# A change to a kernel

A Trainium2 kernel in Tile. Each change is traced through the code before it is run; then its result is given, and at the end why.

## The inputs

From the reference program:

~~~python
D_MODEL = 2048
BATCH = 1
SEQ = 256
DEPTH = 2
EPS = 1e-6
D_A = D_MODEL // 2
CONV_WIDTH = 31
D_B = D_MODEL // 2
CHUNK = 128
HEAD_DIM_B = 128
N_HEADS_B = D_B // HEAD_DIM_B
D_IN_AB = 2 * D_A + 2 * D_B
POOL_WINDOWS = (2, 4, 8, 16)
N_POOL_GROUPS = len(POOL_WINDOWS)
D_POOL_GROUP = D_MODEL // N_POOL_GROUPS
D_FF = -(-8 * D_MODEL // (3 * 256)) * 256
N_MOD = 6
N_EVEN = (DEPTH + 1) // 2
N_ODD = DEPTH // 2
kernel_name = "hybrid_conv_gmlp_pool_adaln_trunk"
_first_inputs = setup_inputs
_narrow_inputs = setup_inputs
~~~

The reference program's inputs, by name, type and shape:

~~~text
x: float32 [1, 256, 2048]
c: float32 [1, 2048]
ada_w: float32 [2, 2048, 12288]
ada_b: float32 [2, 12288]
norm_mix_g: float32 [2, 2048]
norm_ffn_g: float32 [2, 2048]
ab_w_in: float32 [1, 2048, 4096]
a_conv_w: float32 [1, 31, 1024]
a_conv_b: float32 [1, 1024]
a_norm_g: float32 [1, 1024]
a_norm_b: float32 [1, 1024]
b_norm_g: float32 [1, 1024]
b_norm_b: float32 [1, 1024]
b_w_s: float32 [1, 8, 128, 128]
b_bias: float32 [1, 8, 128]
ab_w_out: float32 [1, 2048, 2048]
pool_w: float32 [1, 4, 512, 512]
pool_scale: float32 [1, 2048]
ffn_w1: float32 [2, 2048, 5632]
ffn_w3: float32 [2, 2048, 5632]
ffn_w2: float32 [2, 5632, 2048]
final_g: float32 [2048]
~~~

## The kernel

This version passes the check below. Parts that the changes do not touch are left out, as marked.

~~~python
from contextlib import ExitStack
import concourse.bass as bass
import concourse.tile as tile
from concourse import mybir
from concourse.masks import make_identity
from concourse._compat import with_exitstack
F32 = mybir.dt.float32
F32R = mybir.dt.float32r
AF = mybir.ActivationFunctionType
ALU = mybir.AluOpType
PSUM = bass.MemoryType.PSUM
P = 128
D = 2048
KT = D // P
T = 256
NB = T // P
DFF = 5632
DH = D // 2
HT = DH // P
CW = 31
PADA = CW - 1
PADC = 16
EPS = 1e-6
RAW, HL = 12, 4
RATES = 1.28, 0.71, 0.5, 1.0, 1.0
PE2 = False
PE3 = True
FILL = 5
SOON = 100
WINDOWS = (2, 4, 8, 16)
SH1, SC1, G1, SH2, SC2, G2 = range(6)
class Trunk:
    def __init__(self, ctx, tc, ins, out):
        self.ctx, self.tc, self.nc = ctx, tc, tc.nc
        self.i, self.out = ins, out
        self.bg = []
        self.credit = 0.0
        self.late = []
        self.fill = []
        def pool(name, bufs, **kw):
            return ctx.enter_context(tc.tile_pool(name=name, bufs=bufs, **kw))
        self.cpool = pool("const", 1)
        self.xpool = pool("resid", 1)
        self.apool = pool("act", 1)
        self.rawp = pool("raw", RAW)
        self.hip = pool("whi", HL)
        self.lop = pool("wlo", HL)
        self.accp = pool("acc", 1)
        self.gp = pool("gate", 2)
        self.wk = pool("work", 2)
        self.mmp = pool("mmp", 4, space=PSUM)
        self.tpp = pool("tpp", 2, space=PSUM)
        self.adap = pool("adap", 1, space=PSUM)
        self.msp = pool("msp", 1, space=PSUM)
    def consts(self):
        nc, c = self.nc, self.cpool
        i = self.i
        cs = self.wk.tile([KT, P], F32, name="cs", tag="t", bufs=3)
        nc.sync.dma_start(out=cs, in_=i["c"].rearrange("a (k p) -> (a k) p", p=P))
        warm = c.tile([P, 1], F32, name="warm")
        nc.vector.memset(warm, 0.0)
        nc.scalar.activation(warm, warm, AF.Silu)
        self.ident = c.tile([P, P], F32, name="ident")
        make_identity(nc, self.ident)
        self.identr = c.tile([P, P], F32R, name="identr")
        nc.vector.tensor_copy(self.identr, self.ident)
        self.ones = c.tile([P, P], F32, name="ones")
        nc.vector.memset(self.ones, 1.0)
        self.mhalf = c.tile([P, 1], F32, name="mhalf")
        nc.gpsimd.memset(self.mhalf, -0.5)
        self.pick = c.tile([P, 1], F32, name="pick")
        nc.gpsimd.memset(self.pick, 0.0)
        for j in range(4):
            nc.gpsimd.memset(self.pick[32 * j : 32 * j + 1, :], 1.0)
        ps = self.msp.tile([P, 512], F32, name="ps_c", tag="ms")
        nc.tensor.transpose(ps[:, :KT], cs, self.ident[:KT, :KT])
        self.cond = c.tile([P, KT], F32, name="cond")
        nc.scalar.activation(self.cond, ps[:, :KT], AF.Silu)
        stage = self.wk.tile([P, P], F32, name="stage", tag="t", bufs=3)
        nc.vector.memset(stage, 0.0)
        rows = {}
        r = 0
        def put(name, ap, n):
            nonlocal r
            nc.scalar.dma_start(out=stage[r : r + n, :], in_=ap)
            rows[name] = r
            r += n
        put("mix_g", i["norm_mix_g"].rearrange("l (k p) -> (l k) p", p=P), 2 * KT)
        put("ffn_g", i["norm_ffn_g"].rearrange("l (k p) -> (l k) p", p=P), 2 * KT)
        put("conv_b", i["a_conv_b"].rearrange("l (k p) -> (l k) p", p=P), HT)
        put("a_g", i["a_norm_g"].rearrange("l (k p) -> (l k) p", p=P), HT)
        put("a_b", i["a_norm_b"].rearrange("l (k p) -> (l k) p", p=P), HT)
        put("b_bias", i["b_bias"].rearrange("l h t -> (l h) t"), HT)
        ps = self.msp.tile([P, 512], F32, name="ps_c", tag="ms")
        nc.tensor.transpose(ps[:, :P], stage, self.ident)
        cols = c.tile([P, P], F32, name="cols")
        nc.vector.tensor_copy(cols, ps[:, :P])
        self.col = lambda name, k: cols[:, rows[name] + k : rows[name] + k + 1]
        self.cols = lambda name, k, n: cols[:, rows[name] + k : rows[name] + k + n]
        self.adab = c.tile([P, 2, 6 * KT], F32, name="adab")
        for l in range(2):
            st = self.wk.tile([P, P], F32, name="st_b", tag="t", bufs=3)
            nc.scalar.dma_start(out=st[: 6 * KT, :], in_=i["ada_b"][l].rearrange("(k p) -> k p", p=P))
            ps = self.msp.tile([P, 512], F32, name="ps_b", tag="ms")
            nc.tensor.transpose(ps[:, : 6 * KT], st[: 6 * KT, :], self.ident[: 6 * KT, : 6 * KT])
            nc.vector.tensor_copy(self.adab[:, l, :], ps[:, : 6 * KT])
    def bands(self, tiles):
        nc = self.nc
        self.band = {}
        for w, t in zip(WINDOWS, tiles):
            nc.gpsimd.memset(t[:, :3, :], 1.0 / w)
            for n in range(w - 1):
                nc.gpsimd.memset(t[:, 0, n : n + 1], 1.0 / (n + 1))
            for part, off in ((0, 0), (1, P), (2, 0)):
                nc.gpsimd.affine_select(
                    out=t[:, part, :], in_=t[:, part, :], compare_op=ALU.is_ge, fill=0.0,
                    base=w - 1 - off, pattern=[[-1, P]], channel_multiplier=1,
                )
                if part != 1:
                    nc.gpsimd.affine_select(
                        out=t[:, part, :], in_=t[:, part, :], compare_op=ALU.is_ge, fill=0.0,
                        base=0, pattern=[[1, P]], channel_multiplier=-1,
                    )
                    nc.gpsimd.tensor_tensor(t[:, part, :], t[:, part, :], self.ident, op=ALU.subtract)
            self.band[w] = t
            ps = self.msp.tile([P, P], F32, name="ps_bs", tag="ms")
            nc.tensor.matmul(ps, self.ones, t[:, 0, :], start=True, stop=True)
            nc.vector.tensor_copy(t[:, 3, :], ps)
    def load_rows(self, src):
        t = self.wk.tile([P, 512], F32, name="brow", tag="brow", bufs=1)
        self.nc.gpsimd.memset(t, 0.0)
        n = src.shape[0] // 512
        self.nc.sync.dma_start(out=t[0 : 32 * n : 32, :], in_=src.rearrange("(j n) -> j n", n=512))
        return t
    def split(self, raw):
        nc = self.nc
        hi = self.hip.tile([P, 2, 512], F32R, name="hi", tag="hi")
        lo = self.lop.tile([P, 2, 512], F32R, name="lo", tag="lo")
        nc.scalar.copy(hi, raw)
        nc.vector.tensor_tensor(lo, raw, hi.bitcast(F32), op=ALU.subtract)
        for _ in range(FILL):
            self.filler()
        return hi, lo
    def filler(self):
        while self.fill:
            try:
                next(self.fill[0])
                return
            except StopIteration:
                self.fill.pop(0)
    def load(self, w, row0, col0):
        raw = self.rawp.tile([P, 2, 512], F32, name="raw", tag="raw")
        self.nc.sync.dma_start(
            out=raw,
            in_=w[row0 : row0 + 256, col0 : col0 + 512].rearrange("(k p) n -> p k n", p=P),
        )
        return raw
    def load_wide(self, w, row0, col0):
        raw = self.rawp.tile([P, 2, 512], F32, name="raw", tag="raw")
        wide = raw.rearrange("p a n -> p (a n)")
        self.nc.sync.dma_start(out=wide, in_=w[row0 : row0 + P, col0 : col0 + DH])
        return raw, wide
    def unit(self, w, row0, col0, act, ps, first, last, mid=None):
        raws = [self.load(w, row0 + 256 * h, col0) for h in range(2)]
        for h in range(2):
            if h == 1 and mid is not None:
                mid()
            hi, lo = self.split(raws[h])
            for b in range(NB):
                self.products(hi, lo, h, act, b, ps, first)
            for b in range(NB):
                self.products_lo(hi, lo, h, act, b, ps, last)
        self.after_unit()
    def products(self, hi, lo, h, act, b, ps, first):
        nc = self.nc
        for k in range(2):
            kk = 2 * h + k
            nc.tensor.matmul(ps[b], act[b][0][:, kk, :], hi[:, k, :], start=first and kk == 0, stop=False)
            nc.tensor.matmul(ps[b], act[b][1][:, kk, :], hi[:, k, :], start=False, stop=False)
    def products_lo(self, hi, lo, h, act, b, ps, last):
        for k in range(2):
            kk = 2 * h + k
            self.nc.tensor.matmul(
                ps[b], act[b][0][:, kk, :], lo[:, k, :], start=False, stop=last and kk == 3
            )
    def block(self, cells, hooks={}):
        parts = []
# ... lines 188 to 198 left out
        for _ in cells:
            self.after_unit()
    def cells(self, w, rows, col0, acts, ps):
        n = len(rows)
        return [(w, r, col0, a, ps, u == 0, u == n - 1) for u, (r, a) in enumerate(zip(rows, acts))]
    def chain(self, cells):
        for c in cells:
            self.unit(*c)
    def tail(self, cells, resid, entry):
        self.block(
            cells,
            {
                (1, 0): [lambda: self.soon(resid, 0), lambda: self.soon(entry.start, 0)],
                (1, 2 * len(cells) - 1): [lambda: self.soon(entry.prep, 0, 0)],
            },
        )
        self.soon(resid, 1)
        self.soon(entry.start, 1)
    def soon(self, f, *args):
        with self.tc.high_priority(SOON):
            f(*args)
    def after_unit(self):
        late, self.late = self.late, []
        for f in late:
            f()
        self.tick()
    def banks(self):
        return [self.mmp.tile([P, 512], F32, name=f"mm{b}", tag="mm") for b in range(NB)]
    def tick(self):
        self.credit += self.rate
        while self.credit >= 1.0 and self.bg:
            self.credit -= 1.0
            self.step()
        if not self.bg:
            self.credit = 0.0
    def step(self):
        try:
            next(self.bg[0])
        except StopIteration:
            self.bg.pop(0)
            if self.bg:
                self.step()
    def finish(self, gens):
        while any(g in self.bg for g in gens):
            self.step()
        self.credit = 0.0
    def add(self, *gens):
        self.bg.extend(gens)
        return gens
    def mod(self, l, v, on_pe, then):
        nc = self.nc
        w = self.i["ada_w"][l]
        if on_pe:
            ps = self.adap.tile([P, 512], F32, name="ps_ada", tag="ada")
# ... lines 253 to 261 left out
        else:
            ps = None
            for hh in range(2):
                acc = self.accp.tile([P, DH], F32, name="acc", tag="acc")
                for _ in self.weighed(acc, l, v * D + DH * hh):
                    yield
                if ps is None:
                    ps = self.adap.tile([P, 512], F32, name="ps_ada", tag="ada")
                for j in range(2):
                    o = 32 * (2 * hh + j)
                    nc.tensor.matmul(
                        ps[o : o + 32, :], self.ones[:, :32], acc[:, 512 * j : 512 * j + 512],
                        start=True, stop=True, skip_group_check=True,
                    )
                if hh == 0:
                    yield
        rows = self.wk.tile([P, 512], F32, name="rows", tag="rows", bufs=1)
        nc.vector.tensor_tensor(
            rows, ps, self.load_rows(self.i["ada_b"][l, v * D : (v + 1) * D]), op=ALU.add
        )
        then(rows)
        yield
    def weighed(self, acc, l, col0):
        nc = self.nc
        for u in range(KT // 2):
            for k in (2 * u, 2 * u + 1):
                raw = self.load_wide(self.i["ada_w"][l], k * P, col0)[1]
                if k == 0:
                    nc.vector.tensor_scalar(acc, raw, self.cond[:, 0:1], None, op0=ALU.mult)
                else:
                    nc.vector.scalar_tensor_tensor(
                        acc, raw, self.cond[:, k : k + 1], acc, op0=ALU.mult, op1=ALU.add
                    )
            if u < KT // 2 - 1:
                yield
    def mod_full(self, l, v, dst, gname=None, halves=(0, 1)):
        for hh in halves:
            acc = self.accp.tile([P, DH], F32, name="acc", tag="acc")
            for _ in self.weighed(acc, l, v * D + DH * hh):
                yield
            self.put_cols([(acc, self.ones[:, :1])], HT, l, v, HT * hh, dst, gname)
            yield
    def mod_cols(self, l, v, q, on_pe, dst, gname=None):
        nc = self.nc
        if on_pe:
            acc = self.adap.tile([P, 512], F32, name="ps_ada", tag="ada")
        else:
            acc = self.accp.tile([P, 512], F32, name="accq", tag="acc")
        for u in range(4):
            raws = [self.load(self.i["ada_w"][l], 512 * u + 256 * h, v * D + 512 * q) for h in range(2)]
            for j in range(4):
                k = 4 * u + j
                if on_pe:
                    nc.tensor.matmul(
                        acc[32 * j : 32 * j + 32, :], self.cond[:, k : k + 1].to_broadcast([P, 32]), raws[j // 2][:, j % 2, :],
                        start=u == 0, stop=u == 3, skip_group_check=True,
                    )
                elif k == 0:
                    nc.vector.tensor_scalar(acc, raws[j // 2][:, j % 2, :], self.cond[:, 0:1], None, op0=ALU.mult)
                else:
                    nc.vector.scalar_tensor_tensor(
                        acc, raws[j // 2][:, j % 2, :], self.cond[:, k : k + 1], acc, op0=ALU.mult, op1=ALU.add
                    )
            if u < 3:
                yield
        if on_pe:
            rows = self.wk.tile([P, 512], F32, name="rows", tag="rows", bufs=1)
            nc.scalar.copy(rows, acc)
            parts = [(rows, self.pick)]
        else:
            parts = [(acc, self.ones[:, :1])]
        yield
        self.put_cols(parts, 4, l, v, 4 * q, dst, gname)
        yield
    def put_cols(self, parts, n, l, v, k0, dst, gname):
        nc = self.nc
        ps = self.msp.tile([P, 512], F32, name="ps_col", tag="ms")
        for a in range(n):
            for u, (src, one) in enumerate(parts):
                nc.tensor.matmul(
                    ps[:, a : a + 1], src[:, P * a : P * a + P], one,
                    start=u == 0, stop=u == len(parts) - 1,
                )
        bias = self.adab[:, l, v * KT + k0 : v * KT + k0 + n]
        if gname is None:
            nc.vector.tensor_tensor(dst[:, k0 : k0 + n], ps[:, :n], bias, op=ALU.add)
        else:
            t = self.wk.tile([P, KT], F32, name="sc", tag="sc")
            nc.vector.tensor_tensor(t[:, :n], ps[:, :n], bias, op=ALU.add)
            nc.vector.scalar_tensor_tensor(
                dst[:, k0 : k0 + n], t[:, :n], 1.0, self.cols(gname, l * KT + k0, n),
                op0=ALU.add, op1=ALU.mult,
            )
    def to_bcast(self, rows, dst, n=4):
        nc = self.nc
        hi = self.wk.tile([P, 512], F32R, name="rhi", tag="t", bufs=3)
        lo = self.wk.tile([P, 512], F32R, name="rlo", tag="t", bufs=3)
        self.split_act(rows, hi, lo)
        for j in range(n):
            ps = self.msp.tile([P, 512], F32, name="ps_bc", tag="ms")
            one = self.identr[:, 32 * j : 32 * j + 1].to_broadcast([P, P])
            nc.tensor.matmul(ps, one, hi, start=True, stop=False)
            nc.tensor.matmul(ps, one, lo, start=False, stop=True)
            nc.scalar.copy(dst[:, 512 * j : 512 * j + 512], ps)
    def norm_cols(self, e, l, sc, sh, gname):
        e.parts = [
            self.add(self.mod_cols(l, sc, q, True, e.gs, gname), self.mod_cols(l, sh, q, q == 0, e.sh))
            for q in range(4)
        ]
    def bcast(self, l, v, on_pe, dst, times=None):
        def then(rows):
            if times is not None:
                self.nc.vector.tensor_tensor(rows, rows, self.load_rows(times), op=ALU.mult)
            self.to_bcast(rows, dst)
        return self.mod(l, v, on_pe, then)
    def sumsq(self, b, q):
        if q == 0:
            self.ss[b] = self.wk.tile([P, 4], F32, name="ss", tag=f"ss{b}")
        junk = self.wk.tile([P, 512], mybir.dt.bfloat16, name="junk", tag="junk", bufs=1)
        self.nc.scalar.activation(
            junk, self.x[b][:, 512 * q : 512 * q + 512], AF.Square, accum_out=self.ss[b][:, q : q + 1]
        )
    def rstd(self, b):
        nc = self.nc
        s = self.wk.tile([P, 1], F32, name="s", tag=f"s{b}")
        nc.vector.tensor_reduce(s, self.ss[b], axis=mybir.AxisListType.X, op=ALU.add)
        m = self.wk.tile([P, 1], F32, name="m", tag=f"m{b}")
        nc.vector.tensor_scalar(m, s, 1.0 / D, EPS, op0=ALU.mult, op1=ALU.add)
        r = self.wk.tile([P, 1], F32, name="r", tag=f"r{b}")
        nc.gpsimd.tensor_tensor(r, m, self.mhalf, op=ALU.pow)
        return r
    def transposed(self, b, q, r):
        nc = self.nc
        xr = self.wk.tile([P, 512], F32, name="xr", tag="t", bufs=3)
        nc.vector.tensor_scalar(xr, self.x[b][:, 512 * q : 512 * q + 512], r, None, op0=ALU.mult)
        ps = self.tpp.tile([P, 4, P], F32, name="tp", tag="tp")
        for a in range(4):
            nc.tensor.transpose(ps[:, a, :], xr[:, P * a : P * a + P], self.ident)
        return ps
    def act_tiles(self, b, q):
        hi = self.apool.tile([P, 4, P], F32R, name=f"ah{b}{q}")
        lo = self.apool.tile([P, 4, P], F32R, name=f"al{b}{q}")
        return hi, lo
    def split_act(self, src, hi, lo):
        self.nc.scalar.copy(hi, src)
        self.nc.vector.tensor_tensor(lo, src, hi.bitcast(F32), op=ALU.subtract)
    def scaled(self, src, q, b, gs, sh):
        nc = self.nc
        h = self.wk.tile([P, 4, P], F32, name="h32", tag="h32")
        for a in (0, 2, 1, 3):
            k = 4 * q + a
            g, t = gs[:, k : k + 1], sh[:, k : k + 1]
            if a < 2:
                nc.scalar.activation(h[:, a, :], src[:, a, :], AF.Identity, scale=g, bias=t)
            else:
                nc.vector.tensor_scalar(h[:, a, :], src[:, a, :], g, t, op0=ALU.mult, op1=ALU.add)
        hi, lo = self.act_tiles(b, q)
        self.split_act(h, hi, lo)
        return hi, lo
    def prep_norm(self, e, b, q):
        e.act[q][b] = self.scaled(self.transposed(b, q, e.r[b]), q, b, e.gs, e.sh)
    def prep_late(self, e, b, q):
        (self.prep_norm if q < 3 else self.prep_plain)(e, b, q)
    def prep_plain(self, e, b, q):
        t = self.apool.tile([P, 4, P], F32, name=f"xT{b}{q}", tag=f"al{b}{q}")
        self.nc.scalar.copy(t, self.transposed(b, q, e.r[b]))
        e.act[q][b] = t
    def advance(self, g, n):
        for _ in range(n if g in self.bg else 0):
            next(g, None)
    def close(self, g):
        if g in self.bg:
            for _ in g:
                pass
            self.bg.remove(g)
    def between(self, gens, slot):
        for g in gens:
            if slot < 4:
                self.advance(g, 1)
            elif slot == 4:
                self.close(g)
    def started(self, e, w_cols, rate, then=None):
        self.rate = 0.0
        ps = [self.banks(), self.banks()]
        ps.append([self.tpp.tile([P, 512], F32, name=f"mt{b}", tag="tp") for b in range(NB)])
        for g in e.parts[0]:
            self.close(g)
        for q in range(4):
            e.act[q] = [self.scaled(e.act[q][b], q, b, e.gs, e.sh) for b in range(NB)]
            nxt = e.parts[q + 1] if q < 3 else ()
            for u, (w, col0) in enumerate(w_cols):
                self.unit(
                    w, 512 * q, col0, e.act[q], ps[u], q == 0, q == 3, lambda: self.between(nxt, 2 * u)
                )
                self.between(nxt, 2 * u + 1)
            if q == 0 and then is not None:
                then()
        self.rate = rate
        return ps
    def begun(self, e, w_cols, rest):
        self.soon(e.prep, 0, 1)
        ps = [self.banks(), self.banks()]
        cells = [[(w, 512 * q, c, None, None, q == 0, q == 3) for q in range(4)] for w, c in w_cols]
        def at(n, q):
            w, row, c, _, _, first, last = cells[n][q]
            return w, row, c, e.act[q], ps[n], first, last
        late = [(1, 0), (1, 1), (0, 2), (1, 2), (0, 3), (1, 3)]
        slots = [(0, 2), (0, 3), (1, 0), (1, 1), (1, 2), (1, 3)]
        self.block(
            [at(0, 0), at(0, 1)], {at: [lambda c=c: self.soon(e.prep, *c)] for at, c in zip(slots, late)}
        )
        self.unit(*at(0, 2))
        self.chain([at(1, q) for q in range(3)])
        ps.append([self.tpp.tile([P, 512], F32, name=f"mt{b}", tag="tp") for b in range(NB)])
        self.chain([at(2, q) for q in range(3)])
        self.finish(rest)
        e.act[3] = [self.scaled(e.act[3][b], 3, b, e.gs, e.sh) for b in range(NB)]
        self.chain([at(n, 3) for n in range(3)])
        return ps
    def to_act(self, src, hi, lo):
        nc = self.nc
        ps = self.tpp.tile([P, 4, P], F32, name="tp", tag="tp")
        for a in range(4):
            nc.tensor.transpose(ps[:, a, :], src[:, P * a : P * a + P], self.ident)
        nc.scalar.copy(hi, ps)
        nc.vector.tensor_tensor(lo, ps, hi.bitcast(F32), op=ALU.subtract)
    def residual(self, ps, g, q, b, squares):
        nc = self.nc
        t = self.wk.tile([P, 512], F32, name="gy", tag="t", bufs=3)
        xs = self.x[b][:, 512 * q : 512 * q + 512]
        nc.vector.tensor_tensor(t, ps, g[:, 512 * q : 512 * q + 512], op=ALU.mult)
        nc.vector.tensor_tensor(xs, xs, t, op=ALU.add)
        if squares:
            self.sumsq(b, q)
    def mixer_ab(self, e, nxt):
        nc, i = self.nc, self.i
        with ExitStack() as s:
            p = s.enter_context(self.tc.tile_pool(name="ab", bufs=1))
            aT = p.tile([P, HT, PADA + T], F32, name="aT")
            nc.gpsimd.memset(aT[:, :, :PADA], 0.0)
            wcT = p.tile([P, HT, P], F32, name="wcT")
            cw = p.tile([P, HT, 32], F32, name="cw")
            bgb = self.gp.tile([P, D], F32, name="bgb", tag="gate")
            bg, bb = bgb[:, :DH], bgb[:, DH:]
            w_in = i["ab_w_in"][0]
            raw = p.tile([P, 4, 512], F32, name="prm", tag="v")
            ws = raw[:, :2, :].rearrange("p a (h s) -> p (a h) s", s=P)
            cwr = raw[:, 2:, :].rearrange("p a n -> p (a n)")
            nrm = p.tile([P, 2, 512], F32, name="nrm", tag="co")
            nc.gpsimd.memset(nrm, 0.0)
            nc.scalar.dma_start(out=ws, in_=i["b_w_s"][0].rearrange("h t s -> t h s"))
            nc.scalar.dma_start(out=cwr[:CW, :], in_=i["a_conv_w"][0])
            for n, name in enumerate(("b_norm_g", "b_norm_b")):
                nc.scalar.dma_start(out=nrm[0:64:32, n, :], in_=i[name][0].rearrange("(j n) -> j n", n=512))
            def params():
                nc.gpsimd.affine_select(
                    out=ws, in_=ws, compare_op=ALU.is_ge, fill=0.0, base=0,
                    pattern=[[0, HT], [-1, P]], channel_multiplier=1,
                )
                for hh in range(2):
                    ps = self.msp.tile([P, 4, P], F32, name="tp", tag="ms")
                    for a in range(4):
                        nc.tensor.transpose(ps[:, a, :], ws[:, 4 * hh + a, :], self.ident)
                    nc.vector.tensor_copy(wcT[:, 4 * hh : 4 * hh + 4, :], ps)
                    ps = self.msp.tile([P, 4, P], F32, name="tp", tag="ms")
                    for a in range(4):
                        k = 4 * hh + a
                        nc.tensor.transpose(ps[:, a, :CW], cwr[:CW, k * P : k * P + P], self.ident[:CW, :CW])
                    nc.vector.tensor_copy(cw[:, 4 * hh : 4 * hh + 4, :CW], ps[:, :, :CW])
                self.to_bcast(nrm[:, 0, :], bg, 2)
                self.to_bcast(nrm[:, 1, :], bb, 2)
            for b in range(NB):
                e.start(b)
                for q in range(4):
                    e.prep(b, q)
            held = self.started(e, [(w_in, 0), (w_in, DH), (w_in, 512)], RATES[0], params)
            act = e.act
            co = p.tile([P, HT, T], F32, name="co", tag="co")
            vv = p.tile([P, NB, DH], F32, name="vv", tag="v")
            v = [vv[:, b, :] for b in range(NB)]
            def proj(col0):
                ps = self.banks()
                self.chain(self.cells(w_in, range(0, D, 512), col0, act, ps))
                return ps
            mixT = [[None] * NB for _ in range(4)]
            done = []
            def conv(k0):
                for t0 in (k0, k0 + 2):
                    for j in range(CW):
                        for k in (t0, t0 + 1):
                            src = aT[:, k, j : j + T]
                            if j == 0:
                                nc.vector.tensor_scalar(
                                    co[:, k, :], src, cw[:, k, 0:1], self.col("conv_b", k),
                                    op0=ALU.mult, op1=ALU.add,
                                )
                            else:
                                nc.vector.scalar_tensor_tensor(
                                    co[:, k, :], src, cw[:, k, j : j + 1], co[:, k, :],
                                    op0=ALU.mult, op1=ALU.add,
                                )
                            yield
            def norm_a():
                ms = self.msp.tile([P, T], F32, name="ps_ln", tag="ms")
                for k in range(HT):
                    nc.tensor.matmul(ms, self.ones, co[:, k, :], start=k == 0, stop=k == HT - 1)
                mean = p.tile([P, T], F32, name="mean")
                nc.scalar.mul(mean, ms, 1.0 / DH)
                yield
                sq = p.tile([P, HT, T], F32, name="sq", tag="v")
# ... lines 572 to 576 left out
                ms = self.msp.tile([P, NB], F32, name="ps_var", tag="ms")
# ... lines 578 to 584 left out
                rv = p.tile([P, NB], F32, name="rv")
# ... lines 586 to 588 left out
                rw = p.tile([P, NB, P], F32, name="rw")
                nc.vector.tensor_copy(rw, rv.unsqueeze(2).to_broadcast([P, NB, P]))
                ms = self.msp.tile([P, T], F32, name="ps_rstd", tag="ms")
# ... lines 592 to 608 left out
            def gated(q, pv, pg):
                for b in range(NB):
                    sg = self.wk.tile([P, 512], F32, name="sg", tag="s1")
                    nc.scalar.activation(sg, pg[b], AF.Sigmoid)
                    at = self.wk.tile([P, 512], F32, name="at", tag="hm")
                    nc.vector.tensor_tensor(at, sg, pv[b], op=ALU.mult)
                    def post(at=at, q=q, b=b):
                        ps = self.msp.tile([P, 4, P], F32, name="tp", tag="ms")
                        for a in range(4):
                            nc.tensor.transpose(ps[:, a, :], at[:, P * a : P * a + P], self.ident)
                        nc.scalar.copy(aT[:, 4 * q : 4 * q + 4, PADA + b * P : PADA + (b + 1) * P], ps)
                    self.late.append(post)
# ... lines 621 to 628 left out
            for b in range(NB):
                st = self.wk.tile([P, 2, nc.vector.BN_STATS_DIM], F32, name="st", tag="st")
                for q in range(2):
                    nc.vector.bn_stats(out=st[:, q, :], in_=v[b][:, 512 * q : 512 * q + 512])
                mv = self.wk.tile([P, nc.vector.BN_AGGR_DIM], F32, name="mv", tag="mv")
                nc.vector.bn_aggr(out=mv, in_=st)
                m = self.wk.tile([P, 1], F32, name="m", tag=f"m{b}")
# ... lines 636 to 640 left out
            def mix(b):
                for hh in range(2):
                    ps = self.tpp.tile([P, 4, P], F32, name="tp", tag="tp")
                    for a in range(4):
                        h = 4 * hh + a
                        nc.tensor.matmul(ps[:, a, :], wcT[:, h, :], v[b][:, h * P : h * P + P], start=True, stop=True)
                    for a in range(4):
                        h = 4 * hh + a
                        nc.scalar.activation(
                            v[b][:, h * P : h * P + P], ps[:, a, :], AF.Identity, bias=self.col("b_bias", h)
                        )
            self.late.append(lambda: [mix(b) for b in range(NB)])
            for q in range(2):
                pu = proj(D + 512 * q)
                for b in range(NB):
                    bo = self.wk.tile([P, 512], F32, name="bo", tag="hm")
# ... lines 657 to 666 left out
                    def resid(b):
                        self.residual(ps[b], self.g1, n, b, half == 0)
# ... lines 669 to 679 left out
    def mix_tiles(self, b, q):
        hi = self.apool.tile([P, 4, P], F32R, name=f"mh{b}{q}", tag=f"ah{b}{q}")
        lo = self.apool.tile([P, 4, P], F32R, name=f"ml{b}{q}", tag=f"al{b}{q}")
        return hi, lo
    def prep_pool(self, e, b, g):
        nc = self.nc
        gs, sh = e.gs, e.sh
        band = self.band[WINDOWS[g]]
        if b == 0:
            e.sums = self.wk.tile([P, 4], F32, name="sums", tag="sums")
# ... lines 690 to 692 left out
        t = self.wk.tile([P, 512], F32, name="xc", tag=("s1", "hm")[b])
        nc.vector.tensor_scalar(t, self.x[b][:, 512 * g : 512 * g + 512], e.r[b], None, op0=ALU.mult)
        e.xc[b] = t
        ps = self.tpp.tile([P, 4, P], F32, name="tp", tag="tp")
# ... lines 697 to 702 left out
        pl = self.wk.tile([P, 4, P], F32, name="h32", tag="h32")
# ... lines 704 to 714 left out
        hi, lo = self.mix_tiles(b, g)
        self.split_act(pl, hi, lo)
        e.act[g][b] = (hi, lo)
    def mixer_c(self, e, nxt):
        for g in range(4):
            ps = self.banks()
            cells = self.cells(self.i["pool_w"][0, g], (0,), 0, (e.act[g],), ps)
            def resid(b):
                self.residual(ps[b], self.g1, g, b, True)
# ... lines 724 to 732 left out
    def ffn(self, p, l, e, nxt, gen_g2, rest):
# ... lines 734 to 737 left out
        held = {}
# ... lines 739 to 750 left out
        def up(which, n):
            if (which, n) in held:
                return held.pop((which, n))
            ps = self.banks()
            cells = self.cells(w1 if which == 1 else w3, range(0, D, 512), 512 * n, act, ps)
            self.chain(cells)
            return ps
        posts = []
        for gi, grp in enumerate(groups):
            hid = []
            for ci, n in enumerate(grp):
# ... lines 762 to 766 left out
                for b in range(NB):
                    t = self.wk.tile([P, 512], F32, name="s1", tag="s1")
# ... lines 769 to 772 left out
                for b in range(NB):
                    hm = self.wk.tile([P, 512], F32, name="hm", tag="hm")
                    nc.vector.tensor_tensor(hm, s1[b], p3[b], op=ALU.mult)
                    hi = p.tile([P, 4, P], F32R, name=f"hh{b}{ci}", tag=f"hh{b}{ci}")
                    lo = p.tile([P, 4, P], F32R, name=f"hl{b}{ci}", tag=f"hl{b}{ci}")
# ... lines 778 to 784 left out
            elif gi == 2 and l == 0:
                spare = "hh03", "hh13", "hl03", "hl13"
                self.bands([p.tile([P, 4, P], F32, name=f"band{t}", tag=t) for t in spare])
            for n in range(4):
                ps = self.banks()
                last = gi == len(groups) - 1
                cells = self.cells(w2, [512 * m for m in grp], 512 * n, hid, ps)
                def resid(b):
                    self.residual(ps[b], self.g2, n, b, last)
                if last and n == 3:
                    self.chain(cells[:-2])
                    self.tail(cells[-2:], resid, nxt)
                    break
                self.chain(cells)
                for b in range(NB):
                    resid(b)
                    if last and l == 1:
                        xs = self.x[b][:, 512 * n : 512 * n + 512]
                        nc.vector.tensor_tensor(xs, xs, self.fg[:, 512 * n : 512 * n + 512], op=ALU.mult)
    def finish_out(self, b, r):
        nc = self.nc
        x, fg = self.x[b], self.fg
        nc.vector.scalar_tensor_tensor(x[:, 1536:], x[:, 1536:], r, fg[:, 1536:], op0=ALU.mult, op1=ALU.mult)
        nc.scalar.activation(x[:, :DH], x[:, :DH], AF.Copy, scale=r)
        nc.vector.tensor_scalar(x[:, DH:1536], x[:, DH:1536], r, None, op0=ALU.mult)
        for q, eng in ((1, nc.sync), (0, nc.scalar)):
            sl = slice(DH * q, DH * q + DH)
            eng.dma_start(out=self.out[0, b * P : (b + 1) * P, sl], in_=x[:, sl])
    def gate(self):
        return self.gp.tile([P, D], F32, name="gate", tag="gate")
    def run(self):
        nc, i = self.nc, self.i
        self.ss = [None] * NB
        self.consts()
        self.x = []
        for b in range(NB):
            xb = self.xpool.tile([P, D], F32, name=f"x{b}")
            nc.sync.dma_start(out=xb, in_=i["x"][0, b * P : (b + 1) * P, :])
            self.x.append(xb)
            for q in range(4):
                self.sumsq(b, q)
        def cols(name):
            return self.cpool.tile([P, KT], F32, name=name)
        mix0 = Entry(self, self.prep_plain, cols("gs01"), cols("sh00"))
        ffn0 = Entry(self, self.prep_plain, cols("gs04"), cols("sh03"))
        mix1 = Entry(self, self.prep_pool, cols("gs11"), cols("sh10"))
        ffn1 = Entry(self, self.prep_late, cols("gs14"), cols("sh13"))
        last = Entry(self, None, None, None)
        self.norm_cols(mix0, 0, SC1, SH1, "mix_g")
        self.finish(mix0.parts[0][:1])
        self.g1 = self.gate()
        self.gen_g1 = self.add(self.bcast(0, G1, True, self.g1))
        scale = [self.mod_cols(0, SC2, q, True, ffn0.gs, "ffn_g") for q in range(4)]
        shift = [self.mod_cols(0, SH2, q, False, ffn0.sh) for q in range(4)]
        self.add(*scale, *shift)
        ffn0.parts = list(zip(scale, shift))
        self.mixer_ab(mix0, ffn0)
        self.g2 = self.gate()
        g2 = self.add(self.bcast(0, G2, False, self.g2))
        with ExitStack() as s:
            p = s.enter_context(self.tc.tile_pool(name="ffn", bufs=1))
            self.g1 = self.gate()
            more = self.add(
                self.mod_full(1, SC1, mix1.gs, "mix_g"), self.mod_full(1, SH1, mix1.sh),
                self.bcast(1, G1, False, self.g1, times=i["pool_scale"][0]),
                self.mod_full(1, SC2, ffn1.gs, "ffn_g", (0,)), self.mod_full(1, SH2, ffn1.sh, None, (0,)),
                self.mod_cols(1, SC2, 2, PE2, ffn1.gs, "ffn_g"), self.mod_cols(1, SH2, 2, PE2, ffn1.sh),
            )
            self.ffn(p, 0, ffn0, mix1, g2, None)
            self.finish(more)
            self.rate = RATES[3]
            rest = self.add(
                self.mod_cols(1, SC2, 3, PE3, ffn1.gs, "ffn_g"), self.mod_cols(1, SH2, 3, PE3, ffn1.sh)
            )
            self.mixer_c(mix1, ffn1)
            self.rate = RATES[4]
            self.g2 = self.gate()
            g2 = self.add(self.bcast(1, G2, False, self.g2))
            self.fg = self.gate()
            nc.sync.dma_start(out=self.fg, in_=i["final_g"].partition_broadcast(P))
            self.ffn(p, 1, ffn1, last, g2, rest)
class Entry:
    def __init__(self, t, prep, gs, sh):
        self.t, self.how, self.gs, self.sh = t, prep, gs, sh
        self.r, self.xc = [None] * NB, [None] * NB
        self.act = [[None] * NB for _ in range(4)]
        self.parts = []
    def start(self, b):
        self.r[b] = self.t.rstd(b)
        if self.how is None:
            self.t.finish_out(b, self.r[b])
    def prep(self, b, q):
        if self.how is not None:
            self.how(self, b, q)
@with_exitstack
def trunk_kernel(ctx: ExitStack, tc: tile.TileContext, ins, out):
    Trunk(ctx, tc, ins, out).run()
_INS = [
# ... lines 883 to 886 left out
def kernel(**inputs):
# ... lines 888 to 893 left out
    arrays, ins = {}, {}
    for name in _INS:
        a = _np.ascontiguousarray(inputs[name])
        arrays[f"in_{name}_dram"] = a
        ins[name] = nc.dram_tensor(
            f"in_{name}_dram", a.shape, _mybir.dt.from_np(a.dtype), kind="ExternalInput"
        ).ap()
    out = nc.dram_tensor("out_0_dram", (1, T, D), F32, kind="ExternalOutput").ap()
# ... lines 902 to 906 left out
~~~

## The check

Each version is built for the chip and then run in the instruction-level simulator with its race detector on. The run must end, and the outputs must be finite and agree with the reference within bounds. A version can fail by a data race, a semaphore race, a deadlock, NaN or inf, wrong values, a read of memory that it has not written, or a refusal by the build. The simulator fills memory that was never written with NaN and refuses most reads of bytes that still belong to an earlier tile. Tile gives a tile its slot at its first write; tiles of one tag take their slots in the order in which the code first writes them, while other ready work may be reordered; a deadlock over slots is found when the kernel is built. The race detector takes semaphore waits and drains, with what follows from them, as order. Queue order serves between TensorE's matmuls and transposes, except in the row-tile case below; on another engine it does not order a compute instruction's write after an earlier compute instruction's read, whatever the distance. It also counts as data races, when nothing orders them, two engines on one PSUM bank and 32-partition quadrant, reads included; two matmuls from different row tiles of one tiling mode into one bank and quadrant; and two Pool instructions in which different Q7 cores both read or both write the same 16 partitions, the cores being counted from each operand's start partition. A wait on an engine's compute instruction covers its earlier compute instructions. Most reads of SBUF or PSUM bytes last written under another tensor's name are refused, padding included.

## Change 1, to the kernel above

~~~diff
--- before.py
+++ after.py
@@ -1,4 +1,4 @@
-from contextlib import ExitStack
+from contextlib import ExitStack, contextmanager
 import concourse.bass as bass
 import concourse.tile as tile
 from concourse import mybir
@@ -9,6 +9,9 @@
 AF = mybir.ActivationFunctionType
 ALU = mybir.AluOpType
 PSUM = bass.MemoryType.PSUM
+ENG = mybir.EngineType
+ORDERED = (ENG.PE, ENG.DVE, ENG.Activation, ENG.SP)
+AFTER = mybir.DependencyInfo(mybir.DependencyClass.NoSync, mybir.DependencyReason.DATA)
 P = 128
 D = 2048
 KT = D // P
@@ -55,8 +58,6 @@
     def consts(self):
         nc, c = self.nc, self.cpool
         i = self.i
-        cs = self.wk.tile([KT, P], F32, name="cs", tag="t", bufs=3)
-        nc.sync.dma_start(out=cs, in_=i["c"].rearrange("a (k p) -> (a k) p", p=P))
         warm = c.tile([P, 1], F32, name="warm")
         nc.vector.memset(warm, 0.0)
         nc.scalar.activation(warm, warm, AF.Silu)
@@ -72,38 +73,66 @@
         nc.gpsimd.memset(self.pick, 0.0)
         for j in range(4):
             nc.gpsimd.memset(self.pick[32 * j : 32 * j + 1, :], 1.0)
+    def opening(self, e):
+        nc, c, i = self.nc, self.cpool, self.i
+        sc, sh = e.parts[0]
+        cs = self.wk.tile([KT, P], F32, name="cs", tag="t", bufs=3)
+        nc.sync.dma_start(out=cs, in_=i["c"].rearrange("a (k p) -> (a k) p", p=P))
         ps = self.msp.tile([P, 512], F32, name="ps_c", tag="ms")
         nc.tensor.transpose(ps[:, :KT], cs, self.ident[:KT, :KT])
         self.cond = c.tile([P, KT], F32, name="cond")
         nc.scalar.activation(self.cond, ps[:, :KT], AF.Silu)
-        stage = self.wk.tile([P, P], F32, name="stage", tag="t", bufs=3)
-        nc.vector.memset(stage, 0.0)
+        def tokens(b):
+            nc.sync.dma_start(out=self.x[b], in_=i["x"][0, b * P : (b + 1) * P, :])
+            for q in range(4):
+                self.sumsq(b, q)
+        def entry(b):
+            e.start(b)
+            for q in range(4):
+                e.prep(b, q)
+        stage = c.tile([P, P], F32, name="stage")
+        nc.gpsimd.memset(stage, 0.0)
         rows = {}
         r = 0
         def put(name, ap, n):
             nonlocal r
-            nc.scalar.dma_start(out=stage[r : r + n, :], in_=ap)
+            nc.sync.dma_start(out=stage[r : r + n, :], in_=ap)
             rows[name] = r
             r += n
+        next(sc)
+        next(sc)
+        tokens(0)
+        next(sc)
         put("mix_g", i["norm_mix_g"].rearrange("l (k p) -> (l k) p", p=P), 2 * KT)
+        tokens(1)
+        entry(0)
+        next(sc)
         put("ffn_g", i["norm_ffn_g"].rearrange("l (k p) -> (l k) p", p=P), 2 * KT)
+        st = [self.wk.tile([P, P], F32, name=f"st_b{l}", tag="t", bufs=3) for l in range(2)]
+        for l in range(2):
+            nc.sync.dma_start(out=st[l][: 6 * KT, :], in_=i["ada_b"][l].rearrange("(k p) -> k p", p=P))
+        next(sh)
         put("conv_b", i["a_conv_b"].rearrange("l (k p) -> (l k) p", p=P), HT)
         put("a_g", i["a_norm_g"].rearrange("l (k p) -> (l k) p", p=P), HT)
         put("a_b", i["a_norm_b"].rearrange("l (k p) -> (l k) p", p=P), HT)
         put("b_bias", i["b_bias"].rearrange("l h t -> (l h) t"), HT)
+        next(sh)
+        self.adab = c.tile([P, 2, 6 * KT], F32, name="adab")
+        for l in range(2):
+            ps = self.msp.tile([P, 512], F32, name="ps_b", tag="ms")
+            nc.tensor.transpose(ps[:, : 6 * KT], st[l][: 6 * KT, :], self.ident[: 6 * KT, : 6 * KT])
+            nc.vector.tensor_copy(self.adab[:, l, :], ps[:, : 6 * KT])
+        entry(1)
         ps = self.msp.tile([P, 512], F32, name="ps_c", tag="ms")
         nc.tensor.transpose(ps[:, :P], stage, self.ident)
         cols = c.tile([P, P], F32, name="cols")
         nc.vector.tensor_copy(cols, ps[:, :P])
         self.col = lambda name, k: cols[:, rows[name] + k : rows[name] + k + 1]
         self.cols = lambda name, k, n: cols[:, rows[name] + k : rows[name] + k + n]
-        self.adab = c.tile([P, 2, 6 * KT], F32, name="adab")
-        for l in range(2):
-            st = self.wk.tile([P, P], F32, name="st_b", tag="t", bufs=3)
-            nc.scalar.dma_start(out=st[: 6 * KT, :], in_=i["ada_b"][l].rearrange("(k p) -> k p", p=P))
-            ps = self.msp.tile([P, 512], F32, name="ps_b", tag="ms")
-            nc.tensor.transpose(ps[:, : 6 * KT], st[: 6 * KT, :], self.ident[: 6 * KT, : 6 * KT])
-            nc.vector.tensor_copy(self.adab[:, l, :], ps[:, : 6 * KT])
+        self.close(sc)
+        next(sh)
+        next(sh)
+        self.close(sh)
     def bands(self, tiles):
         nc = self.nc
         self.band = {}
@@ -301,7 +330,7 @@
                 yield
             self.put_cols([(acc, self.ones[:, :1])], HT, l, v, HT * hh, dst, gname)
             yield
-    def mod_cols(self, l, v, q, on_pe, dst, gname=None):
+    def mod_cols(self, l, v, q, on_pe, dst, gname=None, staged=False):
         nc = self.nc
         if on_pe:
             acc = self.adap.tile([P, 512], F32, name="ps_ada", tag="ada")
@@ -322,7 +351,7 @@
                     nc.vector.scalar_tensor_tensor(
                         acc, raws[j // 2][:, j % 2, :], self.cond[:, k : k + 1], acc, op0=ALU.mult, op1=ALU.add
                     )
-            if u < 3:
+            if u < 3 or staged:
                 yield
         if on_pe:
             rows = self.wk.tile([P, 512], F32, name="rows", tag="rows", bufs=1)
@@ -330,7 +359,8 @@
             parts = [(rows, self.pick)]
         else:
             parts = [(acc, self.ones[:, :1])]
-        yield
+        if not staged:
+            yield
         self.put_cols(parts, 4, l, v, 4 * q, dst, gname)
         yield
     def put_cols(self, parts, n, l, v, k0, dst, gname):
@@ -365,7 +395,10 @@
             nc.scalar.copy(dst[:, 512 * j : 512 * j + 512], ps)
     def norm_cols(self, e, l, sc, sh, gname):
         e.parts = [
-            self.add(self.mod_cols(l, sc, q, True, e.gs, gname), self.mod_cols(l, sh, q, q == 0, e.sh))
+            self.add(
+                self.mod_cols(l, sc, q, True, e.gs, gname, staged=True),
+                self.mod_cols(l, sh, q, q == 0, e.sh, staged=True),
+            )
             for q in range(4)
         ]
     def bcast(self, l, v, on_pe, dst, times=None):
@@ -440,7 +473,18 @@
                 self.advance(g, 1)
             elif slot == 4:
                 self.close(g)
-    def started(self, e, w_cols, rate, then=None):
+    @contextmanager
+    def in_order(self):
+        traced = self.nc.cur_bb.bb.instructions
+        n = len(traced)
+        yield
+        before = {}
+        for ins in traced[n:]:
+            if ins.engine in ORDERED:
+                if ins.engine in before:
+                    self.tc.add_manual_dep(ins, before[ins.engine].name, AFTER, reason="in_order")
+                before[ins.engine] = ins
+    def started(self, e, w_cols, rate, then={}):
         self.rate = 0.0
         ps = [self.banks(), self.banks()]
         ps.append([self.tpp.tile([P, 512], F32, name=f"mt{b}", tag="tp") for b in range(NB)])
@@ -450,12 +494,17 @@
             e.act[q] = [self.scaled(e.act[q][b], q, b, e.gs, e.sh) for b in range(NB)]
             nxt = e.parts[q + 1] if q < 3 else ()
             for u, (w, col0) in enumerate(w_cols):
-                self.unit(
-                    w, 512 * q, col0, e.act[q], ps[u], q == 0, q == 3, lambda: self.between(nxt, 2 * u)
-                )
-                self.between(nxt, 2 * u + 1)
-            if q == 0 and then is not None:
-                then()
+                raws = [self.load(w, 512 * q + 256 * h, col0) for h in range(2)]
+                cuts = [self.split(raw) for raw in raws]
+                for h, (hi, lo) in enumerate(cuts):
+                    for b in range(NB):
+                        self.products(hi, lo, h, e.act[q], b, ps[u], q == 0)
+                    for b in range(NB):
+                        self.products_lo(hi, lo, h, e.act[q], b, ps[u], q == 3)
+                    self.between(nxt, 2 * u + h)
+                self.after_unit()
+            if q in then:
+                then[q]()
         self.rate = rate
         return ps
     def begun(self, e, w_cols, rest):
@@ -509,10 +558,11 @@
             cwr = raw[:, 2:, :].rearrange("p a n -> p (a n)")
             nrm = p.tile([P, 2, 512], F32, name="nrm", tag="co")
             nc.gpsimd.memset(nrm, 0.0)
-            nc.scalar.dma_start(out=ws, in_=i["b_w_s"][0].rearrange("h t s -> t h s"))
-            nc.scalar.dma_start(out=cwr[:CW, :], in_=i["a_conv_w"][0])
-            for n, name in enumerate(("b_norm_g", "b_norm_b")):
-                nc.scalar.dma_start(out=nrm[0:64:32, n, :], in_=i[name][0].rearrange("(j n) -> j n", n=512))
+            def tables():
+                nc.sync.dma_start(out=ws, in_=i["b_w_s"][0].rearrange("h t s -> t h s"))
+                nc.sync.dma_start(out=cwr[:CW, :], in_=i["a_conv_w"][0])
+                for n, name in enumerate(("b_norm_g", "b_norm_b")):
+                    nc.sync.dma_start(out=nrm[0:64:32, n, :], in_=i[name][0].rearrange("(j n) -> j n", n=512))
             def params():
                 nc.gpsimd.affine_select(
                     out=ws, in_=ws, compare_op=ALU.is_ge, fill=0.0, base=0,
@@ -530,11 +580,11 @@
                     nc.vector.tensor_copy(cw[:, 4 * hh : 4 * hh + 4, :CW], ps[:, :, :CW])
                 self.to_bcast(nrm[:, 0, :], bg, 2)
                 self.to_bcast(nrm[:, 1, :], bb, 2)
-            for b in range(NB):
-                e.start(b)
-                for q in range(4):
-                    e.prep(b, q)
-            held = self.started(e, [(w_in, 0), (w_in, DH), (w_in, 512)], RATES[0], params)
+            with self.in_order():
+                self.opening(e)
+                held = self.started(
+                    e, [(w_in, 0), (w_in, DH), (w_in, 512)], RATES[0], {0: tables, 1: params}
+                )
             act = e.act
             co = p.tile([P, HT, T], F32, name="co", tag="co")
             vv = p.tile([P, NB, DH], F32, name="vv", tag="v")
@@ -816,13 +866,7 @@
         nc, i = self.nc, self.i
         self.ss = [None] * NB
         self.consts()
-        self.x = []
-        for b in range(NB):
-            xb = self.xpool.tile([P, D], F32, name=f"x{b}")
-            nc.sync.dma_start(out=xb, in_=i["x"][0, b * P : (b + 1) * P, :])
-            self.x.append(xb)
-            for q in range(4):
-                self.sumsq(b, q)
+        self.x = [self.xpool.tile([P, D], F32, name=f"x{b}") for b in range(NB)]
         def cols(name):
             return self.cpool.tile([P, KT], F32, name=name)
         mix0 = Entry(self, self.prep_plain, cols("gs01"), cols("sh00"))
@@ -831,7 +875,6 @@
         ffn1 = Entry(self, self.prep_late, cols("gs14"), cols("sh13"))
         last = Entry(self, None, None, None)
         self.norm_cols(mix0, 0, SC1, SH1, "mix_g")
-        self.finish(mix0.parts[0][:1])
         self.g1 = self.gate()
         self.gen_g1 = self.add(self.bcast(0, G1, True, self.g1))
         scale = [self.mod_cols(0, SC2, q, True, ffn0.gs, "ffn_g") for q in range(4)]
~~~

### Trace

1. The diff, in its order.
 - Imports and constants: `contextmanager`, `ORDERED` (PE, DVE, Activation, SP) and `AFTER`, a NoSync edge kind.
 - `consts`: loses the `cs` tile (tag "t", 3 slots) and everything from the `c` transpose on.
 - `opening(e)`: new. It holds `cs`, `cond`, the x loads with `sumsq`, `stage` (now in the const pool), `st_b0`/`st_b1` (tag "t"), `adab`, `cols`, both entries and hand-placed `next` calls on `sc`, `sh`.
 - `mod_cols`: `staged` moves one yield from after the `rows` copy to before it. `norm_cols` passes `staged=True`.
 - `in_order`: chains the traced instructions of each engine.
 - `started`: both loads and splits come before the products, `between` is called at `2 * u + h`, and `then` becomes a dictionary.
 - `mixer_ab`: table loads move into `tables` on SP, and opening plus `started` run under `in_order`.
 - `run`: x tiles are created without loads, and `self.finish(mix0.parts[0][:1])` goes.

2. Are the moved reads still preceded by their writes? `self.x[b]` is written by `tokens(b)`, and `sumsq` reads it in the same call. `cond` is written before the first `next(sc)`. `ident`, `pick` and `ones` stay in `consts`. `adab` and `self.cols` are set before `self.close(sc)`, where `put_cols` first reads them for "mix_g". All 128 rows of `stage` are covered: 32+32+8+8+8+8 = 96 loaded, the rest zero by memset. Each name has its writer.

3. Is the tag "t" sequence with 3 slots sound? First writes: `cs`; four `xr` of `entry(0)`; `st_b0`, `st_b1`; four `xr` of `entry(1)`. `cs` is released by its transpose. Each `xr` is released by its four transposes, whose `tp` bank (2 slots) is released by `self.nc.scalar.copy(t, self.transposed(...))`. `st_b0` and `st_b1` are released by the `adab` transposes, traced before `entry(1)`. Each release is traced before the write that needs it, so tag "t" holds no cycle in itself.

4. The `raw` tag: `sc` takes 2 loads per trip, 8 after four trips. `sh` takes raws 9 to 12 in its first two trips, then reuses 1 to 4, already read by `sc` matmuls. No shortage.

5. Now the yields of `mod_cols` with `staged=True`. Trips u = 0, 1, 2, 3 each end at `if u < 3 or staged: yield`. The fourth `next(sc)` runs u = 3 and stops there. `nc.scalar.copy(rows, acc)` has not been traced. Before the change the generator fell from u = 3 straight into that copy and yielded afterwards.

6. Where does `sc` keep its sum? `norm_cols` gives `sc` `True` for on_pe, so `acc = self.adap.tile([P, 512], F32, name="ps_ada", tag="ada")`. The pool is `self.adap = pool("adap", 1, space=PSUM)`: one slot. `sh` gets `q == 0`, which for `parts[0]` is also true, so its `acc` is another tile of tag "ada" in that same slot.

7. The order in `opening`, counted by hand. `next(sc)` occurs four times: two first, one after `tokens(0)`, one after `entry(0)`. Then `next(sh)` runs trip 0: its first matmul, with `start=u == 0`, writes the new `ps_ada`. Then a second `next(sh)`, the `adab` transposes, `entry(1)`, the `stage` transpose, `cols`, and only then `self.close(sc)`, which traces the scalar copy out of the first `ps_ada`. The second tile's first write is thus traced ahead of the first tile's last read.

8. Is that fatal by itself? A tile gets its slot at its first write, so the `sh` matmul must wait until the `sc` tile is released, and the release depends on all its accessors, the later-traced copy included. Were the scheduler free, it could place the copy early: it needs only the `sc` matmuls and the `rows` slot. Reordering of ready work would close the suspicion, so the answer rests on `in_order`.

9. What does `in_order` add? `with self.in_order():` encloses `self.opening(e)`. For each traced instruction whose engine is in `ORDERED`, an edge runs to the previous one of that engine. PE and Activation are both in it. `add_manual_dep(ins, before[ins.engine].name, ...)` is meant to make `ins` come after its predecessor. The edge enforces an order in the schedule although it is NoSync.

10. Following the chain with real instructions:
 - M = the first `sh` matmul on `acc[0:32, :]`. It waits for the single "ada" slot.
 - That slot is freed after C = `nc.scalar.copy(rows, acc)` of `sc`.
 - C is on Activation, behind A = the last `nc.scalar.copy` of `entry(1)` (b = 1, q = 3), since `entry(1)` is traced before `close(sc)`.
 - A reads `ps`, written by X = the transposes of `entry(1)` on PE.
 - X is on PE, traced after both `next(sh)` calls, so the edges put X behind M.
 Thus M waits for C, C for A, A for X, X for M. No other slot exists and no engine can go ahead. The cycle is closed on every schedule.

11. Could some link be missing? `prep_plain` is the function of `mix0`, and `how` is not None, so `entry(1)` does issue transposes and scalar copies. `self.close(sc)` finds `sc` in `self.bg` because `norm_cols` used `self.add`, and `self.finish` no longer runs it beforehand. `next(sc)` by hand never removes it from `bg`. Reading the edge in the opposite sense would set each engine's order against its data dependencies, which gives no escape either.

12. The later parts: in `started`, q ≥ 1 puts `sh` on VectorE with `accq` from `accp`, and `sc` alone on "ada". `between` runs slots 0 to 3 as advances and slot 4 as a close, with slot 5 idle; so the later `ps_ada` tiles follow one another cleanly. Only `parts[0]` overlaps two tiles.

13. The order of products in `started`: `cuts` holds two `hi` and two `lo` tiles of 4 slots each, whose readers follow before the next unit's splits. The lambda with late binding is gone. The reads of `nrm` and `raw` in `params` at q = 1 follow `tables` at q = 0. `nrm[0:64:32, n, :]` starts at partition 0 as before. SP carries more loads, which alters only issue order. Lines left out of `norm_a`, `mod` and others do not touch this part.

14. Weighing: steps 2, 3, 4, 12 and 13 close. Step 10 is a cycle between the one-slot "ada" tag and the forced PE and Activation orders, independent of timing, and met when the schedule is made, before anything runs. The remaining doubt is whether the manual edges bind the scheduler as written; if they did not, the copy could move up and the kernel might run. The forecast is a deadlock over the slot, found at the build.

Verdict before the run: it deadlocks (chance of passing: 8 in 100).

### Result

The version deadlocked.

~~~text
DeadlockException: Deadlock detected!
Tile brow_5019 (needed by I-5020, InstMemset from kernel.py::160) is waiting for a slot of tag 'brow' (without tag= or offset=, a tile's tag is its name) of pool 'work' (bufs=1); all of that tag's slots are held by brow_1992.
Tile ps_ada_245 (needed by I-250, InstMatmult from kernel.py::344) is waiting for a slot of tag 'ada' of pool 'adap' (bufs=1); all of that tag's slots are held by ps_ada_144.
Tile raw_411 (needed by I-412, InstDMACopy from kernel.py::182) is waiting for a slot of tag 'raw' (without tag= or offset=, a tile's tag is its name) of pool 'raw' (bufs=12); all of that tag's slots are held by raw_246, raw_248, raw_258, raw_260, raw_329, raw_331, raw_337, raw_339, raw_377, raw_379, raw_402, raw_404.
If the tiles on a line above must be live at the same time, raise bufs= for their tag or give some of them another tag.
  line 945, in kernel: with _tile.TileContext(nc) as tc:
~~~

## Trying a fix

Step 10 of the trace found it: I-250 is M, the first `sh` matmul, and its `ps_ada_245` waits for the one "ada" slot held by `ps_ada_144`, the `sc` sum. `sc` of part 0 must copy that sum out on its fourth `next`, before `sh` starts.

~~~diff
--- before.py
+++ after.py
@@ -397,5 +397,5 @@
         e.parts = [
             self.add(
-                self.mod_cols(l, sc, q, True, e.gs, gname, staged=True),
+                self.mod_cols(l, sc, q, True, e.gs, gname, staged=q > 0),
                 self.mod_cols(l, sh, q, q == 0, e.sh, staged=True),
             )
~~~

The fourth `next(sc)` now traces trip 3 and the copy into `rows`, so "ada" is released before the first `sh` matmul; `close(sc)` still runs `put_cols` after `adab` and `cols`, and frees the one `rows` slot before `close(sh)` copies. Later parts stay staged. The raw and brow waits look like followers of the stall. The remaining risk is a race or a second cycle hidden behind the NoSync chains; every other replaced tile in the region has its readers traced earlier. Chance of passing: 82 in 100.

The patched version passed the check.

The run confirms that tracing the `sc` copy with trip 3 removes the cycle, so the patch cures the fault; the patched version was not run on a chip. The cause's "must copy that sum out on its fourth `next`" is too narrow. By the printed code, a copy traced anywhere after trip 3 and before `entry(1)` has the same place in the Activation order, and so does not stand behind M; the other places were not run. Given up is only the yield of `sc` between trip 3 and the copy in part 0. Later parts need no mending: `sh` is on VectorE there.

## Why change 1 failed

The rule comes from the stated slot behaviour and from `in_order`: the forced order and the data dependencies together must not put the last reader of a one-slot tile behind the next tile's first write. Here the copy stood behind the scalar copies of `entry(1)`, and these behind M. Before the change no such edges existed, `self.finish(mix0.parts[0][:1])` ran `sc` to its end first, and `mod_cols` traced the copy before yielding after u = 3.

On a chip. The build stops while the instructions are being ordered, so no program exists and nothing reaches a chip.

The trace in hindsight. Steps 7 and 10 decided it. Step 10 has one false clause, "no engine can go ahead": the message shows that SP had filled all 12 raw slots and was held at raw_411, and that Pool work had come as far as needing brow_5019 for I-5020. The circle itself holds. The first result settles the doubt of step 14, whether the manual edges bind the scheduler: a free copy would have released ps_ada_144. Step 11's remark on the opposite sense of the edge is a guess, not run. The patched version passed, so the raw and brow waits followed from the same fault, and no second fault showed.

To carry over. When a change forces traced order on several engines, look at each tile that must wait for a slot, and follow the forced order and the data dependencies through every engine: they must not put the last use of the tile that holds the slot behind the first write of the tile that waits. Tracing that last use first is a simple way to be sure, but not the only one.
